# A change to a kernel

A Trainium2 kernel in raw Bass. Each change is traced through the code before it is run; then its result is given, and at the end why.

## The inputs

From the reference program:

~~~python
D_MODEL = 1024
BATCH = 1
SEQ = 256
DEPTH = 2
N_MEM = 256
D_MIX = D_MODEL
HGRN_DK = 128
HGRN_DV = 128
HGRN_WIDTH = D_MIX // 2
HGRN_HEADS = HGRN_WIDTH // HGRN_DV
HGRN_KW = HGRN_HEADS * HGRN_DK
FOX_DH = 64
FOX_WIDTH = D_MIX - HGRN_WIDTH
FOX_HEADS = FOX_WIDTH // FOX_DH
CHUNK = 64
Q_BLOCK = 128
D_FF = 2816
CROSS_HEADS = 4
CROSS_DH = D_MODEL // CROSS_HEADS
EPS = 1e-6
N_IN = 2 * HGRN_KW + 2 * HGRN_WIDTH + 3 * FOX_WIDTH + FOX_HEADS
HEAD_DIM = 64
ROPE_THETA = 500000.0
ROT_DIMS = HEAD_DIM // 4
NORM_EPS = 1e-6
MASK_BIG = 1e30
NSA_HEADS = 8
NSA_KV_GROUPS = 2
NSA_HPG = NSA_HEADS // NSA_KV_GROUPS
CMP_LEN = 32
CMP_STRIDE = 16
CMP_HIDDEN = 2 * HEAD_DIM
SEL_LEN = 64
SEL_TOPN = 16
SEL_LOCAL = 2
WIN_LEN = 512
DIL_HEADS = 8
DIL_PAIRS = ((128, 1), (512, 4), (2048, 16))
MLA_HEADS = 16
MLA_Q_RANK = 256
MLA_KV_RANK = 128
MLA_NOPE = 64
MLA_ROPE = 32
MLA_V = 64
NSA_Q_W = NSA_HEADS * HEAD_DIM
NSA_KV_W = NSA_KV_GROUPS * HEAD_DIM
NSA_GATE_W = 3 * NSA_HEADS
def setup_inputs(seed=0):
    out = dict(first_inputs(seed))
    for name, value in second_inputs(seed + 1).items():
        if name != "x":
            out[name + "_2"] = value
    return out
def setup_inputs(seed=0):
    import zlib
    import numpy as np
    out = dict(_drawn_inputs(seed))
    spreads = {}
    factors = {'cross_norm': 7.37,
     'mem_norm': 4.362,
     'ffn1_norm_2': 4.638,
     'ffn2_norm_2': 5.34,
     'mix_norm_2': 5.552,
     'nsa_cmp_pos_k_2': 8.0,
     'mla_q_norm_2': 8.0,
     'mla_kv_norm_2': 8.0,
     'final_norm_2': 8.08,
     'nsa_cmp_pos_v_2': 2.952}
    for name, (base, spread) in spreads.items():
        noise = np.random.default_rng([zlib.crc32(name.encode()), seed]).standard_normal(out[name].shape)
        drawn = base * np.exp(spread * noise) if base else spread * noise
        out[name] = jnp.asarray(drawn.astype(out[name].dtype))
    for name, factor in factors.items():
        out[name] = (out[name] * factor).astype(out[name].dtype)
    return out
~~~

## The kernel

This version passes the check below. Parts that the changes do not touch are left out, as marked.

~~~python
import numpy as np
import concourse.bass as bass
from concourse import mybir
F32 = mybir.dt.float32
F32R = mybir.dt.float32r
ALU = mybir.AluOpType
ACTF = mybir.ActivationFunctionType
AX = mybir.AxisListType
P = 128
D = 1024
S = 256
NT = S // P
KT = D // P
# ... lines 14 to 34 left out
SLOT = KT * 512
# ... lines 36 to 77 left out
class Signal:
    counting = True
    def __init__(self, nc, name, by=1):
        self.sem, self.by = nc.alloc_semaphore(name), by
        self.value, self.raised = {}, 0
    def __getitem__(self, key):
        return self.sem, self.value.get(key, 0) if Signal.counting else self.value[key]
    def tick(self, key):
        self.raised += self.by
        if Signal.counting:
            assert key not in self.value, key
            self.value[key] = self.raised
        assert self.value[key] == self.raised, key
        return self.sem, self.by
# ... lines 92 to 118 left out
def program(nc, a, c, out):
    def sb(name, shape):
        return nc.alloc_sbuf_tensor(name, shape, F32)
    psum = nc.alloc_psum_tensor("psum", [P, 8, 512], F32)
# ... lines 123 to 134 left out
    ARENA = 26 * 1024 + 256
# ... lines 136 to 142 left out
    arena, arena_r = place("arena", [P, ARENA])
    hT, heads_hi = place("heads_hi", [P, KT, S])
# ... lines 145 to 149 left out
    ring, ring_r = place("ring", [P, 2, SLOT])
    OUT_PARTS = ARENA - 4 * KT // 2 * 512
# ... lines 152 to 157 left out
    signals = []
    def signal(name, by=1):
        signals.append(Signal(nc, name, by))
        return signals[-1]
    x_in, mem_in, setup_in = signal("x_in", 16), signal("mem_in", 16), signal("setup_in", 16)
    mix_in, wide_in, stored = signal("mix_in", 16), signal("wide_in", 16), signal("stored", 16)
    ring_in = [signal(f"ring_in{s}", 16) for s in range(2)]
    gu_in = [signal(f"gu_in{s}", 16) for s in range(2)]
    dn_in = [signal(f"dn_in{s}", 16) for s in range(2)]
    x_new, squared, mean_square, rms, hat_done = (signal(n) for n in ("x_new", "squared", "mean_square", "rms", "hat_done"))
    turned, h_hi, h_lo, h_act, h_dve = (signal(n) for n in ("turned", "h_hi", "h_lo", "h_act", "h_dve"))
    gu_hi, gu_lo, dn_hi, dn_lo = (signal(n) for n in ("gu_hi", "gu_lo", "dn_hi", "dn_lo"))
    gu_done, gu_cross, gu_sum, dn_done = signal("gu_done"), signal("gu_cross"), signal("gu_sum"), signal("dn_done")
    gated, combined, hid_hi_done, hid_lo_done = (signal(n) for n in ("gated", "combined", "hid_hi", "hid_lo"))
    product, product_out = signal("product"), signal("product_out")
    mem_ready, mem_turned, mem_T = signal("mem_ready"), signal("mem_turned"), signal("mem_T")
    setup_pe, setup_act, setup_dve, setup_pool = (signal(f"setup_{n}") for n in ("pe", "act", "dve", "pool"))
    gates_act, gates_dve, keys_done, zeroed, head_rms = (signal(n) for n in ("gates_act", "gates_dve", "keys_done", "zeroed", "head_rms"))
    spread, spread_relu, spread_exp, spread_q, spread_sum = (signal(n) for n in ("spread", "spread_relu", "spread_exp", "spread_q", "spread_sum"))
    picked, diag_sum, diag_done = (signal(n) for n in ("picked", "diag_sum", "diag_done"))
    lin_scored, lin_added, lin_summed, lin_out = (signal(n) for n in ("lin_scored", "lin_added", "lin_summed", "lin_out"))
    oh_act, oh_done, fox_z, fox_u, fox_c = (signal(n) for n in ("oh_act", "oh_done", "fox_z", "fox_u", "fox_c"))
    scored, masked, biased, exped, summed, gate_in, scaled = (signal(n) for n in ("scored", "masked", "biased", "exped", "summed", "gate_in", "scaled"))
    prob_turned, prob_T, weighed = signal("prob_turned"), signal("prob_T"), signal("weighed")
# ... lines 182 to 187 stand in the diff
    even_pe, even_pos, even_gate, even_sig, even_hid = (signal(f"even_{n}") for n in ("pe", "pos", "gate", "sig", "hid"))
    even_kv, even_pc, even_exp = (signal(f"even_{n}") for n in ("kv", "pc", "exp"))
    mla_pe, kr_in = signal("mla_pe"), signal("kr_in")
    latent_sq, latent_mean, latent_rms, latent_hat, latent_act, latent_dve = (signal(f"latent_{n}") for n in ("sq", "mean", "rms", "hat", "act", "dve"))
    turn, cycle, emptied_by = [0], [8], [None] * 8
    def bank(PE, emptied, b=None):
        if b is None:
            b = turn[0] % cycle[0]
            turn[0] += 1
        if emptied_by[b]:
            PE.wait_ge(*emptied_by[b])
        emptied_by[b] = emptied
        return b
    FFN_NORM = (0, 3, 4, 7, 9, 11, 12, 14)
    MIX_NORM = lambda l: 4 * l + 1
    CROSS_NORM = lambda l: 4 * l + 2
    END1, EVEN_NORM, MLA_NORM, END2 = 8, 10, 13, 15
    gain_of = {}
    for l in range(DEPTH):
        for n, g in ((4 * l, 0), (4 * l + 1, 1), (4 * l + 2, 2), (4 * l + 3, 4)):
            gain_of[n] = lambda k, g=g, l=l: gains[:, g, l, k:k + 1]
        for n, g in ((FFN_NORM[4 + 2 * l], 5), ((EVEN_NORM, MLA_NORM)[l], 6), (FFN_NORM[5 + 2 * l], 7)):
            gain_of[n] = lambda k, g=g, l=l: gains[:, g, l, k:k + 1]
    ffn_w = [tuple(a[f"ffn{n}_w_{part}"][l] for part in ("gate", "up", "down")) for l in range(DEPTH) for n in (1, 2)]
# ... lines 212 to 233 left out
    def pe_turn(PE, n, emptied):
        for k0 in range(0, KT, 4):
            PE.wait_ge(*hat_done[n, 0])
            banks = [bank(PE, emptied(k)) for k in range(k0, k0 + 4)]
# ... lines 238 to 243 left out
    turned_at, product_at, misc_at, out_at, heads_at, score_at = {}, {}, {}, {}, {}, {}
    prob_at, mem_at, rot_at, diag_at, lin_at = {}, {}, {}, {}, {}
    def act_parts(ACT, n, hi):
        for k in range(KT):
            ACT.wait_ge(*turned[n, k])
            ACT.activation(hi[:, k, :], psum[:, turned_at[n, k], 0:S], ACTF.Copy,
                           scale=gain_of[n](k)).then_inc(*h_hi.tick((n, k)))
    def dve_parts(DVE, n, hi, lo):
        for k in range(KT):
            DVE.wait_ge(*h_hi[n, k])
            DVE.scalar_tensor_tensor(lo[:, k, :], psum[:, turned_at[n, k], 0:S], gain_of[n](k), hi[:, k, :].bitcast(F32),
                                     ALU.mult, ALU.subtract).then_inc(*h_lo.tick((n, k)))
    def act_plain(ACT, n):
        for k in range(0, KT, 2):
            ACT.wait_ge(*turned[n, k])
            ACT.activation(hT[:, k, :], psum[:, turned_at[n, k], 0:S], ACTF.Copy,
                           scale=gain_of[n](k)).then_inc(*h_act.tick((n, k)))
    def dve_plain(DVE, n):
        for k in range(1, KT, 2):
            DVE.wait_ge(*turned[n, k])
            DVE.tensor_scalar(hT[:, k, :], psum[:, turned_at[n, k], 0:S], gain_of[n](k), None,
# ... lines 265 to 269 left out
    LOADS += [("even", w) for w in ("kv", "w", "c", "qb", "kb", "vb", "wo0", "wo1")]
    LOADS += [("mla", w) for w in ("in", "uq", "wo0", "wo1")]
    slot_of = {name: n % 2 for n, name in enumerate(LOADS)}
    def weights(name, k, n, of=None):
        return (of or ring)[:, slot_of[name], 0:k * n].rearrange("p (k n) -> p k n", k=k)
    def sp_load(SP, name, src, emptied=None):
        if emptied:
            SP.wait_ge(*emptied)
        SP.dma_start(weights(name, src.shape[1], src.shape[2]), src).then_inc(*ring_in[slot_of[name]].tick(name))
    def loaded(name):
        return ring_in[slot_of[name]][name]
    take = carve(arena_r, ARENA)
# ... lines 282 to 321 left out
    def act_gu_hi(ACT, f, b, j):
        s = b % 2
        ACT.wait_ge(*gu_in[s][f, b, 1])
        ACT.activation(gu_hi_t[:, s, j, :], flat(gu_w[:, s, j, :, :]), ACTF.Copy).then_inc(*gu_hi.tick((f, b, j)))
    def dve_gu_lo(DVE, f, b, j):
        s = b % 2
        DVE.wait_ge(*gu_hi[f, b, j])
        DVE.tensor_tensor(gu_lo_t[:, s, j, :], flat(gu_w[:, s, j, :, :]), gu_hi_t[:, s, j, :].bitcast(F32),
                          ALU.subtract).then_inc(*gu_lo.tick((f, b, j)))
    def act_dn_hi(ACT, f, b):
        s = b % 2
        ACT.wait_ge(*dn_in[s][f, b])
        ACT.activation(dn_hi_t[:, s, :], dn_w[:, s, :], ACTF.Copy).then_inc(*dn_hi.tick((f, b)))
    def dve_dn_lo(DVE, f, b):
        s = b % 2
        DVE.wait_ge(*dn_hi[f, b])
        DVE.tensor_tensor(dn_lo_t[:, s, :], dn_w[:, s, :], dn_hi_t[:, s, :].bitcast(F32),
                          ALU.subtract).then_inc(*dn_lo.tick((f, b)))
# ... lines 340 to 349 left out
    def pe_ffn(PE, f):
# ... lines 351 to 353 left out
        for b in range(FB):
            s = b % 2
            for j in range(2):
                g = bank(PE, gu_sum[f, b], GU[s][j])
# ... lines 358 to 372 left out
    def pe_down(PE, f, b):
        s, last = b % 2, b == FB - 1
        if b == 0:
            for i in range(NT):
                for half in range(2):
                    bank(PE, x_new[FFN_NORM[f] + 1, i, half], ACC[2 * i + half])
        PE.wait_ge(*dn_lo[f, b])
        PE.wait_ge(*hid_lo_done[f, b])
        for i in range(NT):
            for p, (l, r) in enumerate(((hid_hi_t, dn_hi_t), (hid_hi_t, dn_lo_t), (hid_lo_t, dn_hi_t))):
# ... lines 383 to 390 left out
    def act_ffn(ACT, f):
# ... lines 392 to 396 left out
        for b in range(FB):
            s = b % 2
            ACT.wait_ge(*gu_done[f, b])
            ACT.activation(cross_t[:, s, :, :], psum[:, GU[s][0]:GU[s][1] + 1, S:2 * S], ACTF.Copy).then_inc(*gu_cross.tick((f, b)))
# ... lines 401 to 405 left out
            ACT.activation(hid_hi_t[:, s, :], hidden[:, s, :], ACTF.Copy).then_inc(*hid_hi_done.tick((f, b)))
# ... lines 407 to 414 left out
    def dve_ffn(DVE, f):
# ... lines 416 to 420 left out
        for b in range(FB):
# ... lines 422 to 430 left out
            DVE.tensor_tensor(hid_lo_t[:, s, :], hidden[:, s, :], hid_hi_t[:, s, :].bitcast(F32),
                              ALU.subtract).then_inc(*hid_lo_done.tick((f, b)))
# ... lines 433 to 445 left out
    def out_hi_part(at, ch):
        if at == MIX_PARTS and ch == 0:
            return flat(hat_r[:, :, :]).rearrange("p (k n) -> p k n", k=kc)
        return arena_r[:, at + ch * kc * 512:at + (ch + 1) * kc * 512].rearrange("p (k n) -> p k n", k=kc)
# ... lines 450 to 454 left out
    def out_chunk(st, ch, of=None):
        return weights(out_load(st, ch // 2), KT, 512, of)[:, (ch % 2) * kc:(ch % 2 + 1) * kc, :]
    def act_out_hi(ACT, st, at, ch):
        ACT.wait_ge(*loaded(out_load(st, ch // 2)))
        ACT.activation(out_hi_part(at, ch), out_chunk(st, ch), ACTF.Copy).then_inc(*out_hi.tick((st, ch)))
    def dve_out_lo(DVE, st, at, ch):
        DVE.wait_ge(*out_hi[st, ch])
        DVE.tensor_tensor(out_chunk(st, ch, ring_r), out_chunk(st, ch), out_hi_part(at, ch).bitcast(F32),
                          ALU.subtract).then_inc(*out_lo.tick((st, ch)))
    def pe_out(PE, st, n, at, ready, *between):
        for m, (i, ch) in enumerate(OUT_ORDER):
# ... lines 466 to 468 left out
            if ch % 2 == 0:
                out_at[st, i, half] = bank(PE, x_new[n, i, half], 2 * half + i)
            PE.wait_ge(*store_lo[st, ready[ch % 2]])
            PE.wait_ge(*out_lo[st, ch])
            for p, (h, w) in enumerate(((head_hi, out_hi_part(at, ch)), (head_hi, out_chunk(st, ch, ring_r)), (head_lo, out_hi_part(at, ch)))):
# ... lines 474 to 478 left out
    def act_out(ACT, n, next_ffn=None):
        for m, (i, ch) in enumerate(OUT_ORDER):
# ... lines 481 to 485 left out
    def dve_out(DVE, st, n, next_ffn=None):
        for m, (i, ch) in enumerate(OUT_ORDER):
# ... lines 488 to 503 left out
    def act_store(ACT, st, k, n, ready, gain=1.0):
        ACT.wait_ge(*ready)
        ACT.activation(head_hi(st, k, n), psum[:, heads_at[st, k], 0:n * S], ACTF.Copy, scale=gain).then_inc(*store_hi.tick((st, k)))
    def dve_store(DVE, st, k, n, gain=1.0):
        DVE.wait_ge(*store_hi[st, k])
        DVE.scalar_tensor_tensor(head_lo(st, k, n), psum[:, heads_at[st, k], 0:n * S], gain, head_hi(st, k, n).bitcast(F32),
                                 ALU.mult, ALU.subtract).then_inc(*store_lo.tick((st, k)))
# ... lines 511 to 515 left out
    def pe_pair_scores(PE, A, s, parts):
        banks = score_at[A, s] = [bank(PE, masked[A, s], s % 2 * 2 + e) for e in range(2)]
        for i, (at, w) in enumerate(SEGS):
# ... lines 519 to 525 left out
    def dve_pair_max(DVE, A, s, room, mask, scale):
# ... lines 527 to 530 left out
        for e in range(2):
            for i, (at, w) in enumerate(SEGS):
# ... lines 533 to 537 left out
    def act_pair_exp(ACT, A, s, room):
        r = s % 3
        ACT.wait_ge(*biased[A, s])
        for e in range(2):
            for i, (at, w) in enumerate(SEGS):
# ... lines 543 to 545 left out
    def dve_pair_diag(DVE, A, s, room, gate=None):
# ... lines 547 to 559 left out
    def pe_pair_turn(PE, A, s, room):
        r = s % 3
        banks = [bank(PE, prob_T[A, s], 4 + e) for e in range(2)]
# ... lines 563 to 568 left out
    def act_pair_T(ACT, A, s, room):
# ... lines 570 to 572 left out
        ACT.activation(room["pT"][:, s % 2], psum[:, 4:6, 0:W_PAIR], ACTF.Copy).then_inc(*prob_T.tick((A, s)))
    def pe_pair_weigh(PE, A, s, room, tile, v, first=True, last=True, more=None, b=6):
        PE.wait_ge(*prob_T[A, s])
        if first:
            heads_at[A, tile] = bank(PE, store_lo[A, tile], b)
# ... lines 578 to 587 left out
    def pe_project_T(PE, key, w, c0, m, src, emptied, norm=None, n_k=KT, b=None):
        b = product_at[key] = bank(PE, emptied, b)
# ... lines 590 to 593 left out
        t.then_inc(*product.tick(key))
    def pe_project_N(PE, key, w, c0, n, i, src, emptied, norm=None, b=None):
        b = product_at[key] = bank(PE, emptied, b)
        for k in range(KT):
            if norm is not None:
                PE.wait_ge(*plain_done(norm, k))
            t = PE.matmul(psum[:, b, 0:n], src[:, k, i * P:(i + 1) * P], w[:, k, c0:c0 + n], start=(k == 0), stop=(k == KT - 1))
        t.then_inc(*product.tick(key))
    def act_product(ACT, key, dst, m, n, fn=ACTF.Copy):
        ACT.wait_ge(*product[key])
        ACT.activation(dst, psum[0:m, product_at[key], 0:n], fn).then_inc(*product_out.tick(key))
    def pe_mem_turn(PE, l):
        PE.wait_ge(*mem_ready["hat"])
        for kt in range(KT):
            b = mem_at[l, kt] = bank(PE, mem_T[l, kt])
# ... lines 609 to 611 left out
    def act_mem_T(ACT, l):
        for kt in range(KT):
            ACT.wait_ge(*mem_turned[l, kt])
            ACT.activation(memT[:, kt, :], psum[:, mem_at[l, kt], 0:S], ACTF.Copy,
                           scale=gains[:, 3, l, kt:kt + 1]).then_inc(*mem_T.tick((l, kt)))
    def pe_mem_k(PE, l, n):
        w = (l, f"wk{n // 4}")
        PE.wait_ge(*mem_T[l, KT - 1])
        PE.wait_ge(*loaded(w))
        pe_project_T(PE, (l, "mk", n), weights(w, KT, 512), (n % 4) * P, P, memT, product_out[l, "mk", n])
    def pe_mem_v(PE, l, n, b=None):
        w = (l, f"wv{n // 2}")
        PE.wait_ge(*loaded(w))
        pe_project_N(PE, (l, "mv", n), weights(w, KT, 512), 0, 512, n % 2, memT, product_out[l, "mv", n], b=b)
# ... lines 626 to 655 left out
    fm_parts, fox_pick = arena_r[0:104, fox_at:fox_at + S], arena_r[0:104, fox_at + S:fox_at + S + 8]
# ... lines 657 to 669 left out
    def sp_hybrid(SP, l):
# ... lines 671 to 677 left out
        sp_load(SP, (l, "q"), part("q"), product[l, "mk", 3])
        sp_load(SP, (l, "hg"), part("hg"), product[l, "z", 3])
        sp_load(SP, (l, "vh"), part("vh"), product[l, "q", 3])
        sp_load(SP, (l, "vf"), part("vf"), product[l, "hg", 1])
        sp_load(SP, (l, "qf"), part("qf"), product[l, "vh", 1])
        sp_load(SP, (l, "kf"), part("kf"), product[l, "vf", 1])
        sp_load(SP, (l, "fg"), part("fg", HEADS_F), product[l, "qf", 3])
        sp_load(SP, (l, "wk1"), half("cross_wk", 1), product[l, "kf", 3])
        sp_load(SP, (l, "wv0"), half("cross_wv", 0), product[l, "fg", 0])
        sp_load(SP, (l, "wo0"), half("w_out", 0), product[l, "mk", 7])
        sp_load(SP, (l, "wo1"), half("w_out", 1), product[l, "mv", 1])
        sp_load(SP, (l, "wv1"), half("cross_wv", 1), out_done[("mix", l), 1, 1])
        sp_load(SP, (l, "wq0"), half("cross_wq", 0), out_done[("mix", l), 3, 1])
        sp_load(SP, (l, "wq1"), half("cross_wq", 1), product[l, "mv", 3])
        sp_load(SP, (l, "co0"), half("cross_wo", 0), product[l, "cq", 3])
        sp_load(SP, (l, "co1"), half("cross_wo", 1), product[l, "cq", 7])
        sp_ffn_start(SP, f + 1, weighed[("cross", l), CROSS_HEADS - 1])
        sp_ffn_split(SP, f + 1, 0)
    def pe_job(PE, l, part, j):
# ... lines 697 to 701 left out
        if j == 0:
            PE.wait_ge(*loaded((l, part)))
        emptied = fox_z[l] if part == "fg" else product_out[l, part, j]
        if part in ("vf", "vh", "hg"):
            pe_project_N(PE, (l, part, j), weights((l, part), KT, 512), 0, 512, j, hT, emptied, n)
        elif part == "fg":
            pe_project_T(PE, (l, part, j), weights((l, part), KT, HEADS_F), 0, HEADS_F, hT, emptied, n)
        else:
            pe_project_T(PE, (l, part, j), weights((l, part), KT, 512), j * P, P, hT, emptied, n)
    def pe_hybrid(PE, l):
# ... lines 712 to 720 left out
        for step in range(len(SPREAD) + 1):
# ... lines 722 to 733 left out
        PE.wait_ge(*product_out[l, "kf", 3])
# ... lines 735 to 739 left out
        for step in range(1, n_pairs + 1):
# ... lines 741 to 753 left out
    def pe_diagonal_sums(PE, l, s):
        r = s % 2
        b = diag_at[l, s] = bank(PE, picked[l, s], 6 + s % 2)
# ... lines 757 to 760 left out
    def pe_linear_scores(PE, l, h):
        b = lin_at[l, h] = bank(PE, lin_added[l, h], 4 + h % 2)
# ... lines 763 to 780 left out
    def pe_linear_sums(PE, l, h, b=None):
        dst, vs = aT[:, h % 2, :], slice(h * P, (h + 1) * P)
        PE.wait_ge(*lin_added[l, h])
        PE.wait_ge(*product_out[l, "vh", 1])
        b = lin_at[l, h, "out"] = bank(PE, lin_out[l, h], b)
# ... lines 786 to 789 left out
    def pe_linear_heads(PE, l):
        st = ("mix", l)
        PE.wait_ge(*oh_done[l, "scaled"])
        for k in range(0, HEADS_H, 2):
            b = heads_at[st, k] = bank(PE, store_lo[st, k], 6 + k // 2)
# ... lines 795 to 798 left out
    def act_job(ACT, l, part, j):
# ... lines 800 to 810 left out
        elif part in ("vf", "vh", "hg"):
            act_product(ACT, (l, part, j), {"vf": vf, "vh": vh, "hg": hg}[part][:, j, :], P, 512, ACTF.Silu if part == "hg" else ACTF.Copy)
        else:
            act_product(ACT, (l, part, j), {"z": hy_z, "q": hy_q, "qf": qf, "kf": kf}[part][:, j, :], P, S,
                        ACTF.Silu if part == "q" else ACTF.Copy)
    def act_hybrid(ACT, l):
# ... lines 817 to 824 left out
        ACT.wait_ge(*product_out[l, "z", 3])
        ACT.activation(flat(hy_u), flat(hy_z), ACTF.Abs).then_inc(*gates_act.tick((l, "abs")))
        ACT.wait_ge(*gates_act[l, "abs"])
        ACT.activation(flat(hy_u), flat(hy_u), ACTF.Exp, scale=-1.0).then_inc(*gates_act.tick((l, "exp")))
# ... lines 829 to 836 left out
        for dst, key in ((q1, "q1"), (q2, "q2")):
            ACT.wait_ge(*gates_dve[l, key])
            ACT.activation(flat(dst), flat(dst), ACTF.Exp).then_inc(*gates_act.tick((l, key)))
        for I in range(1, BL // CH):
# ... lines 841 to 849 left out
        for step in range(len(SPREAD)):
# ... lines 851 to 866 left out
        for step in range(1, n_pairs + 2):
# ... lines 868 to 881 left out
    def act_linear_out(ACT, l, h):
        ACT.wait_ge(*lin_summed[l, h])
        ACT.activation(oh[:, :, h * P:(h + 1) * P], psum[:, lin_at[l, h, "out"], 0:S].rearrange("p (i n) -> p i n", i=NT),
                       ACTF.Copy).then_inc(*lin_out.tick((l, h)))
# ... lines 886 to 888 left out
        ACT.activation(flat(xd), flat(xd), ACTF.Relu, scale=-1.0).then_inc(*spread_relu.tick((l, s)))
        ACT.wait_ge(*spread_relu[l, s])
        ACT.activation(flat(xd), flat(xd), ACTF.Exp, scale=-1.0).then_inc(*spread_exp.tick((l, s)))
    def dve_fox_logit(DVE, l):
        DVE.wait_ge(*product[l, "fg", 0])
        DVE.tensor_scalar(fz, psum[0:HEADS_F, product_at[l, "fg", 0], 0:S], fox_bias[:, l:l + 1], None, ALU.add).then_inc(*fox_z.tick(l))
    def dve_fox_gate(DVE, l):
        DVE.wait_ge(*fox_z[l])
        DVE.wait_ge(*fox_u[l, "ln"])
        DVE.scalar_tensor_tensor(fz, fz, 0.0, fu, ALU.min, ALU.subtract).then_inc(*fox_c.tick((l, "log")))
# ... lines 899 to 910 left out
        for e in range(2):
            t = DVE.scalar_tensor_tensor(fm_parts[e * HD + 32:e * HD + 32 + HEADS_F], fc, -float(DH_F) ** 0.5,
                                         fm_parts[0:HEADS_F].bitcast(F32), ALU.mult, ALU.subtract)
        t.then_inc(*fox_c.tick((l, "lo")))
    def dve_gates(DVE, l):
        oml = bc(lower[:, 1, l, :], HEADS_H, S)
        DVE.wait_ge(*product_out[l, "z", 3])
# ... lines 918 to 927 left out
    def dve_log_forget(DVE, l):
# ... lines 929 to 936 left out
        DVE.tensor_tensor(flat(t1), flat(hy_u), flat(t1), ALU.subtract).then_inc(*gates_dve.tick((l, "f3")))
# ... lines 938 to 943 left out
        DVE.tensor_tensor(flat(q2), flat(q2), flat(q1), ALU.subtract)
        DVE.tensor_tensor(flat(hy_z), flat(hy_z), flat(q1), ALU.subtract).then_inc(*gates_dve.tick((l, "z_ln")))
# ... lines 946 to 955 left out
        DVE.tensor_tensor(t2, g0[:, :, 1:S + 1], hy_z, ALU.subtract).then_inc(*gates_dve.tick((l, "gk")))
    def dve_decayed(DVE, l):
        for dst, n, key in ((q1, CH, "q1"), (q2, BL, "q2")):
            v4 = lambda ap: ap.rearrange("p h (c t) -> p h c t", t=n)
            DVE.tensor_tensor(v4(dst), v4(g0[:, :, 1:S + 1]), bc(g0[:, :, 0:S:n], HEADS_H, S // n, n),
                              ALU.subtract).then_inc(*gates_dve.tick((l, key)))
        gk = g0[:, :, 1:S + 1].rearrange("p h (c s) -> p h c s", s=BL)
        kk = hy_k.rearrange("p h (c s) -> p h c s", s=BL)
        for I in range(1, BL // CH):
            n = CH * I
            DVE.tensor_tensor(k1[:, :, :, I, 0:n], bc(g0[:, :, n:S:BL], HEADS_H, S // BL, n), gk[:, :, :, 0:n],
                              ALU.subtract).then_inc(*gates_dve.tick((l, "k1", I)))
        for cc, at in ((1, 0), (2, 64), (3, 192)):
            n = BL * cc
            t = DVE.tensor_tensor(k2[:, :, at:at + n], bc(g0[:, :, n:n + 1].rearrange("p h o -> p (h o)"), HEADS_H, n),
                                  g0[:, :, 1:n + 1], ALU.subtract)
        t.then_inc(*gates_dve.tick((l, "k2")))
        DVE.wait_ge(*product_out[l, "q", 3])
# ... lines 974 to 976 left out
        for I in range(1, BL // CH):
# ... lines 978 to 983 left out
    def dve_diagonal(DVE, l, s):
# ... lines 985 to 992 left out
        DVE.tensor_tensor(xds[:, s % 2], gq, gk, ALU.subtract).then_inc(*spread.tick((l, s)))
# ... lines 994 to 1013 left out
        for step in range(len(SPREAD) + 1):
# ... lines 1015 to 1052 left out
        for step in range(1, n_pairs + 2):
# ... lines 1054 to 1076 left out
    take = carve(arena, OUT_PARTS)
# ... lines 1078 to 1083 left out
    def cross_piece(l, p, of):
        return weights((l, f"wq{p // 4}"), KT, 512, of)[:, :, (p % 4) * P:(p % 4 + 1) * P]
    def piece_hi(p):
        return piece_room[:, (p + 2) % 3, :].rearrange("p (k n) -> p k n", k=KT)
    def act_piece(ACT, l, p):
        if p < PIECES:
            ACT.wait_ge(*loaded((l, f"wq{p // 4}")))
            if p >= 3:
                ACT.wait_ge(*product[l, "cq", p - 3])
            else:
                ACT.wait_ge(*(turned[CROSS_NORM(l), KT - 1] if p > 0 else squared[CROSS_NORM(l), 1, 1]))
            ACT.activation(piece_hi(p), cross_piece(l, p, ring), ACTF.Copy).then_inc(*cq_hi.tick((l, p)))
    def dve_piece(DVE, l, p):
        if p < PIECES:
            DVE.wait_ge(*cq_hi[l, p])
            DVE.tensor_tensor(cross_piece(l, p, ring_r), cross_piece(l, p, ring), piece_hi(p).bitcast(F32),
                              ALU.subtract).then_inc(*cq_lo.tick((l, p)))
    def pe_cross(PE, l):
# ... lines 1102 to 1120 left out
        pe_out(PE, st, FFN_NORM[2 * l + 1], OUT_PARTS, (2, 6), last_heads, lambda: pe_cross_weigh(PE, l, 3))
    def pe_cross_query(PE, l, p):
        n = CROSS_NORM(l)
        PE.wait_ge(*cq_lo[l, p])
        b = product_at[l, "cq", p] = bank(PE, product_out[l, "cq", p], 6 + p % 2)
        for ps, (w, h) in enumerate(((piece_hi(p), heads_hi), (piece_hi(p), heads_lo), (cross_piece(l, p, ring_r), heads_hi))):
# ... lines 1127 to 1130 left out
        t.then_inc(*product.tick((l, "cq", p)))
    def pe_cross_scores(PE, l, h):
        st = ("cross", l)
        PE.wait_ge(*product_out[l, "cq", 2 * h + 1])
        b = score_at[st, h] = bank(PE, exped[st, h], h)
# ... lines 1136 to 1140 left out
    def pe_cross_turn(PE, l, h):
        st = ("cross", l)
        PE.wait_ge(*scaled[st, h])
        b = prob_at[st, h] = bank(PE, prob_T[st, h], 4 + h % 2)
# ... lines 1145 to 1149 left out
    def pe_cross_weigh(PE, l, h):
        st = ("cross", l)
        PE.wait_ge(*prob_T[st, h])
        b = heads_at[st, 2 * h] = bank(PE, store_lo[st, 2 * h], CROSS_HEADS_AT[h])
# ... lines 1154 to 1166 left out
    def act_cross_T(ACT, l, h):
# ... lines 1168 to 1171 left out
        ACT.activation(cross_pT[:, h % 2, :], psum[:, prob_at[st, h], :], ACTF.Copy).then_inc(*prob_T.tick((st, h)))
    def act_cross(ACT, l):
# ... lines 1174 to 1180 left out
        for p in range(PIECES):
# ... lines 1182 to 1185 left out
            if p == 6:
                act_cross_T(ACT, l, 0)
                act_out_hi(ACT, st, OUT_PARTS, 0)
# ... lines 1189 to 1193 left out
        act_out_hi(ACT, st, OUT_PARTS, 1)
# ... lines 1195 to 1197 left out
        for ch in (2, 3):
            act_out_hi(ACT, st, OUT_PARTS, ch)
# ... lines 1200 to 1216 left out
    def dve_cross(DVE, l):
# ... lines 1218 to 1227 left out
        dve_out_lo(DVE, st, OUT_PARTS, 0)
# ... lines 1229 to 1233 left out
        dve_out_lo(DVE, st, OUT_PARTS, 1)
        dve_store(DVE, st, 4, 2)
        dve_store(DVE, st, 6, 2)
        for ch in (2, 3):
            dve_out_lo(DVE, st, OUT_PARTS, ch)
# ... lines 1239 to 1241 left out
    def act_rotate(ACT, key, rows, ready, room):
        ACT.wait_ge(*ready)
        ACT.activation(room[0:rows, 0, :], psum[0:rows, product_at[key], 0:S], ACTF.Copy).then_inc(*rot_raw.tick(key))
    def pe_rotate(PE, key, rows, room, swap, b=None):
        b = rot_at[key] = bank(PE, rot_part[key], b)
        PE.wait_ge(*rot_raw[key])
        PE.matmul(psum[0:rows, b, 0:S], swap, room[0:rows, 0, :], start=True, stop=True).then_inc(*rot_swapped.tick(key))
    def dve_rotate(DVE, key, rows, room, dst, cos, sin):
        DVE.wait_ge(*rot_raw[key])
        DVE.tensor_tensor(dst, room[0:rows, 0, :], cos, ALU.mult)
        DVE.wait_ge(*rot_swapped[key])
        DVE.tensor_tensor(room[0:rows, 1, :], psum[0:rows, rot_at[key], 0:S], sin, ALU.mult).then_inc(*rot_part.tick(key))
        DVE.wait_ge(*rot_part[key])
        DVE.tensor_tensor(dst, dst, room[0:rows, 1, :], ALU.add).then_inc(*rot_done.tick(key))
    take = carve(arena, OUT_PARTS)
# ... lines 1257 to 1259 left out
    vsw, vb = take(NT, 256), take(NT, 512)
# ... lines 1261 to 1283 left out
    tmp_of = {key: ev_tmp[m % 3] for m, key in enumerate(ROTATED)}
    EV_LATER = [(name, j) for name in ("qb", "kb") for j in range(4)] + [("vb", 0), ("vb", 1)]
    LATER_BANK = 7
    EV_STEPS = [(j, br) for j in range(4) for br in (1, 2)] + [(j, 0) for j in range(4)]
    EV_SCALE = float(HD) ** -0.5
    cmp_w = weights(("even", "c"), 32, P)
    ev_parts = arena_r[:, OUT_PARTS + KT * 512:OUT_PARTS + 2 * KT * 512].rearrange("p (c k n) -> p c k n", c=2, k=KT)
    EV_SPLIT = [("vc", 0), ("ks", 0), ("kw", 0)] + [(name, j) for name in ("qa", "qb", "kb") for j in range(4)]
    EV_COLUMN = {("vc", 0): P, ("ks", 0): 2 * P, ("kw", 0): 0}
    def ev_weight(p, ring_of, arena_of):
        name, j = EV_SPLIT[p]
        c0 = EV_COLUMN.get((name, j), j * P)
        if name == "qa":
            w = arena_of[:, OUT_PARTS:OUT_PARTS + KT * 512].rearrange("p (k n) -> p k n", k=KT)
        else:
            load, n = {"vc": ("kv", 512), "ks": ("kv", 512), "kw": ("w", 280)}.get(name, (name, 512))
            w = weights(("even", load), KT, n, ring_of)
        return w[:, :, c0:c0 + P]
    def ev_loaded(p):
# ... lines 1303 to 1305 left out
        return loaded(("even", {"vc": "kv", "ks": "kv", "kw": "w"}.get(name, name)))
    def ev_key(p):
        return ("even", "vc") if EV_SPLIT[p][0] == "vc" else ("even",) + EV_SPLIT[p]
    def act_ev_piece(ACT, p):
        ACT.wait_ge(*ev_loaded(p))
        if p >= 3:
            ACT.wait_ge(*product[ev_key(p - 3)])
        else:
            ACT.wait_ge(*(turned[EVEN_NORM, KT - 1] if p > 0 else squared[EVEN_NORM, 1, 1]))
        ACT.activation(piece_hi(p), ev_weight(p, ring, arena), ACTF.Copy).then_inc(*ev_hi.tick(p))
    def dve_ev_piece(DVE, p):
        DVE.wait_ge(*ev_hi[p])
        DVE.tensor_tensor(ev_weight(p, ring_r, arena_r), ev_weight(p, ring, arena), piece_hi(p).bitcast(F32),
                          ALU.subtract).then_inc(*ev_lo.tick(p))
    def act_ev_tokens(ACT):
        for k in range(KT):
            ACT.wait_ge(*plain_done(EVEN_NORM, k))
        ACT.activation(ev_parts[:, 0, :, :], hT[:, :, :], ACTF.Copy).then_inc(*ev_hi.tick("tokens"))
    def dve_ev_tokens(DVE):
        DVE.wait_ge(*ev_hi["tokens"])
        DVE.tensor_tensor(ev_parts[:, 1, :, :], hT[:, :, :], ev_parts[:, 0, :, :].bitcast(F32), ALU.subtract).then_inc(*ev_lo.tick("tokens"))
    def ev_passes(p):
        w_hi, w_lo = piece_hi(p), ev_weight(p, ring_r, arena_r)
        return [(w[:, k, :], ev_parts[:, c, k, :], n) for n, (w, c) in enumerate(((w_hi, 0), (w_hi, 1), (w_lo, 0))) for k in range(KT)]
    def pe_ev_split(PE, name, j, emptied, b=None, between=None):
        p = EV_SPLIT.index((name, j))
        key = ev_key(p)
# ... lines 1333 to 1335 left out
        b = product_at[key] = bank(PE, emptied, b)
        passes = ev_passes(p)
        for n, (w, h, _) in enumerate(passes):
# ... lines 1339 to 1341 left out
        t.then_inc(*product.tick(key))
    def sp_even(SP):
# ... lines 1344 to 1351 left out
        for j, name in enumerate(("nsa_cmp_pos_k_2", "nsa_cmp_pos_v_2")):
            for half in range(2):
                SP.dma_start(posr[0:CMP_LEN, j, half * HD:(half + 1) * HD], a[name][0]).then_inc(*mix_in.tick(("even", "pos", j, half)))
        SP.dma_start(arena[:, OUT_PARTS:OUT_PARTS + KT * 512].rearrange("p (k n) -> p k n", k=KT),
                     w_in[:, :, 0:512]).then_inc(*qa_in.tick("even"))
        SP.wait_ge(*product["even", "vs", 1])
        for j, name in enumerate(("k", "v")):
# ... lines 1359 to 1361 left out
        sp_load(SP, ("even", "vb"), w_in[:, :, 2328:2840], product["even", "qb", 3])
        sp_load(SP, ("even", "wo0"), by_rows(a["ev_w_out_2"][0])[:, :, 0:512], product["even", "kb", 3])
        sp_load(SP, ("even", "wo1"), by_rows(a["ev_w_out_2"][0])[:, :, 512:1024], product["even", "vb", 1])
        sp_ffn_start(SP, 5)
        sp_ffn_split(SP, 5, 0)
    def pe_even_qa_compress(PE, j, m):
# ... lines 1368 to 1370 left out
        c = misc_at[name] = bank(PE, even_hid[m])
# ... lines 1372 to 1378 left out
    def pe_even_rotated(PE, name, j, load, c0, last=None):
        key = "even", name, j
        if j == 0:
            PE.wait_ge(*loaded(("even", load[0])))
        pe_project_T(PE, key, weights(("even", load[0]), KT, load[1]), c0, P, hT, rot_raw[key], EVEN_NORM)
        if last:
            pe_rotate(PE, last, P, tmp_of[last[1:]], ev_swap)
    def pe_even(PE):
        n = EVEN_NORM
        pe_turn(PE, n, lambda k: plain_done(n, k))
        kv, wg = weights(("even", "kv"), KT, 512), weights(("even", "w"), KT, 280)
        pe_even_rotated(PE, "kc", 0, ("kv", 512), 0)
        pe_ev_split(PE, "vc", 0, product_out["even", "vc"])
        PE.wait_ge(*mix_in["even", "pos", 1, 1])
        for j in range(2):
            b = misc_at["pos", j] = bank(PE, even_pos[j])
# ... lines 1395 to 1397 left out
        for i in range(NT):
            pe_project_N(PE, ("even", "vs", i), kv, 3 * P, P, i, hT, product_out["even", "vs", i], n)
        pe_ev_split(PE, "kw", 0, rot_raw["even", "kw", 0])
        pe_rotate(PE, ("even", "ks", 0), P, tmp_of["ks", 0], ev_swap)
        for i in range(NT):
            pe_project_N(PE, ("even", "vw", i), wg, P, P + 24, i, hT, even_gate[i], n)
# ... lines 1404 to 1412 left out
        b = misc_at["kcd"] = bank(PE, even_kv["kcd"])
        PE.matmul(psum[0:HD, b, 0:2 * NCMP], w2[:, 0, :], flat(ev_hid[:, 0, :, :]), start=True, stop=True).then_inc(*even_pe.tick("kcd"))
        b = misc_at["vcn"] = bank(PE, even_kv["vcn"])
# ... lines 1416 to 1420 left out
        for odd in range(2):
            b = misc_at["pc", odd] = bank(PE, even_pc["raw", odd])
# ... lines 1423 to 1426 left out
                    t = PE.matmul(psum[:, b, o:o + NCMP], ev_qa[r, j, i * P:(i + 1) * P], kcd[r, j // 2, :], start=True, stop=True,
                                  skip_group_check=True)
            t.then_inc(*even_pe.tick(("pc", odd)))
        pe_even_pair_scores(PE, 0)
        for m in range(2):
            pe_even_later(PE, m)
            pe_even_later_rotate(PE, m)
        PE.wait_ge(*even_pc["gated", 0])
        for h2 in range(4):
            b = misc_at["pcT", h2] = bank(PE, pc_T[h2], 4 + h2 % 2)
            for hh in range(2):
                for i in range(NT):
                    t = PE.transpose(psum[0:NCMP, b, hh * S + i * P:hh * S + (i + 1) * P], pc4[:, i, 2 * h2 + hh, :], ident[:, :])
            t.then_inc(*even_pe.tick(("pcT", h2)))
        n_steps = len(EV_STEPS)
        for step in range(n_steps + 1):
            m = step + 1 if 1 <= step and step + 1 < len(EV_LATER) else None
            if step + 1 < n_steps:
                pe_even_pair_scores(PE, step + 1)
            if m:
                pe_even_later(PE, m)
            if step >= 2:
                pe_even_weigh(PE, step - 2)
            if m:
                pe_even_later_rotate(PE, m)
# ... lines 1452 to 1463 stand in the diff
        name, j = EV_LATER[m]
        if name != "vb":
            pe_rotate(PE, ("even", name, j), P, tmp_of[name, j], ev_swap, LATER_BANK)
    def pe_even_pair_scores(PE, s):
        j, br = EV_STEPS[s]
        if s == 0:
            PE.wait_ge(*doubled["kw", 0])
        if s == 8:
            PE.wait_ge(*rot_done["even", "kb", 3])
        keys = (ksd, kwd)[br - 1][:, j // 2, :] if br else ev_kb[:, j, :]
        pe_pair_scores(PE, "even", s, lambda e: [((ev_qa if br else ev_qb)[e * HD:(e + 1) * HD, j, :], keys[e * HD:(e + 1) * HD, :])])
    def pe_even_weigh(PE, u):
        j, br = EV_STEPS[u]
        if u == 0:
            PE.wait_ge(*product_out["even", "vw", 1])
            PE.wait_ge(*even_kv["vcn"])
            PE.wait_ge(*pc_T[3])
        if u == 8:
            PE.wait_ge(*product_out["even", "vb", 1])
        if br:
            v0 = (br - 1) * P + j // 2 * HD
            pe_pair_weigh(PE, "even", u, even_room, j, lambda e, kt: vsw[:, kt, v0:v0 + HD], br == 1, br == 2,
                          (lambda e: (vcn[0:NCMP, j // 2, :], pcT[0:NCMP, 2 * j + e, :])) if br == 1 else None)
        else:
            pe_pair_weigh(PE, "even", u, even_room, 4 + j, lambda e, kt: vb[:, kt, (2 * j + e) * HD:(2 * j + e + 1) * HD], b=6 + j % 2)
    def act_even_raw(ACT, name, j):
# ... lines 1490 to 1492 left out
        act_rotate(ACT, ("even", name, j), P, product["even", name, j], tmp_of[name, j])
    def act_even(ACT):
# ... lines 1495 to 1511 left out
            act_product(ACT, ("even", "vw", i), vsw[:, i, P:2 * P], P, P)
        for i in range(NT):
            ACT.activation(ev_gates[:, i, :], psum[:, product_at["even", "vw", i], P:P + 24], ACTF.Exp, scale=-1.0).then_inc(*even_gate.tick(i))
        act_even_raw(ACT, "qa", 0)
        act_ev_piece(ACT, 6)
        act_even_raw(ACT, "qa", 1)
        for j, name in enumerate(("ck", "cv")):
            act_even_raw(ACT, "qa", j + 2)
            ACT.wait_ge(*even_pe[name])
            ACT.activation(flat(ev_hid[:, j, :, :]), psum[:, misc_at[name], 0:2 * NCMP], ACTF.Silu).then_inc(*even_hid.tick(j))
        for p in (7, 8):
            act_ev_piece(ACT, p)
        ACT.wait_ge(*even_pc["less", 0])
        ACT.activation(flat(pc), flat(pc), ACTF.Exp).then_inc(*even_exp.tick(0))
        for m in range(2):
            act_ev_piece(ACT, 9 + m)
            act_even_later(ACT, m)
        for h2 in range(4):
            ACT.wait_ge(*even_pe["pcT", h2])
            ACT.activation(flat(pcT[0:NCMP, 2 * h2:2 * h2 + 2, :]), psum[0:NCMP, misc_at["pcT", h2], :], ACTF.Copy).then_inc(*pc_T.tick(h2))
        for step in range(len(EV_STEPS) + 2):
            if step < len(EV_STEPS):
                act_pair_exp(ACT, "even", step, even_room)
            if 1 <= step and step + 1 < len(EV_LATER):
# ... lines 1536 to 1541 stand in the diff
                act_out_hi(ACT, "even", OUT_PARTS, 0)
            if 1 <= step <= len(EV_STEPS):
                act_pair_T(ACT, "even", step - 1, even_room)
            if step == len(EV_STEPS):
                act_out_hi(ACT, "even", OUT_PARTS, 1)
        for ch in (2, 3):
            act_out_hi(ACT, "even", OUT_PARTS, ch)
        act_out(ACT, FFN_NORM[5], 5)
    def act_even_later(ACT, m):
        name, j = EV_LATER[m]
        if name == "vb":
            act_product(ACT, ("even", "vb", j), vb[:, j, :], P, 512)
        else:
            act_even_raw(ACT, name, j)
    def even_tile(u):
        j, br = EV_STEPS[u]
        return j if br else 4 + j
    def dve_even_rotate(DVE, name, j):
        dve_rotate(DVE, ("even", name, j), P, tmp_of[name, j], rot_dst[name, j], ev_cos, ev_sin)
    def dve_doubled(DVE, name, dst, src, ready):
        DVE.wait_ge(*ready)
        for g in range(2):
            for half in range(2):
                t = DVE.tensor_copy(dst[half * HD:(half + 1) * HD, g, :], src[g * HD:(g + 1) * HD, :])
        t.then_inc(*doubled.tick((name, 0)))
# ... lines 1567 to 1577 left out
    def dve_even(DVE):
# ... lines 1579 to 1591 left out
        dve_doubled(DVE, "vc", kvc[:, 1, :, :], ev_raw[:, 1, :], product_out["even", "vc"])
# ... lines 1593 to 1626 left out
        DVE.tensor_tensor(pc, pc, bc(pcs, NT * 8, NCMP), ALU.subtract).then_inc(*even_pc.tick(("less", 0)))
# ... lines 1628 to 1631 left out
        DVE.wait_ge(*even_pc["seen", 0])
        DVE.tensor_reduce(pcs, pc, AX.X, ALU.add).then_inc(*even_pc.tick(("sum", 0)))
        DVE.wait_ge(*even_pc["sum", 0])
        DVE.scalar_tensor_tensor(pci, pcs, 0.0, pcs, ALU.is_equal, ALU.add).then_inc(*even_pc.tick(("safe", 0)))
        DVE.wait_ge(*even_pc["safe", 0])
        DVE.reciprocal(pci, pci).then_inc(*even_pc.tick(("inv", 0)))
        DVE.wait_ge(*even_pc["inv", 0])
        pi3 = pci.rearrange("p (i h) -> p i h", i=NT)
        DVE.tensor_tensor(pi3, pi3, gate_of[:, :, :, 0], ALU.mult).then_inc(*even_pc.tick(("gate", 0)))
        DVE.wait_ge(*even_pc["gate", 0])
        DVE.tensor_tensor(pc, pc, bc(pci, NT * 8, NCMP), ALU.mult).then_inc(*even_pc.tick(("gated", 0)))
        for m in range(2):
            dve_ev_piece(DVE, 9 + m)
            dve_even_rotate(DVE, *EV_LATER[m])
        DVE.tensor_scalar(flat(dilated), flat(dilated), 1.0 / EV_SCALE, None, ALU.mult).then_inc(*even_sig.tick("dilated"))
        DVE.wait_ge(*even_sig["dilated"])
        for step in range(len(EV_STEPS) + 2):
            if step < len(EV_STEPS):
                dve_pair_max(DVE, "even", step, even_room, ev_causal if EV_STEPS[step][1] else dilated, EV_SCALE)
            if 1 <= step <= len(EV_STEPS):
                j, br = EV_STEPS[step - 1]
                dve_pair_diag(DVE, "even", step - 1, even_room,
                              gate_of[:, :, 2 * j:2 * j + 2, br].rearrange("p i e -> p e i") if br else None)
            if 1 <= step and step + 10 < len(EV_SPLIT):
# ... lines 1656 to 1661 stand in the diff
                dve_out_lo(DVE, "even", OUT_PARTS, 0)
            if step == len(EV_STEPS):
                dve_out_lo(DVE, "even", OUT_PARTS, 1)
        for ch in (2, 3):
            dve_out_lo(DVE, "even", OUT_PARTS, ch)
        dve_out(DVE, "even", FFN_NORM[5], 5)
    def pool_even(POOL):
        pool_norm(POOL, FFN_NORM[5])
    take = carve(arena, OUT_PARTS)
    ml_cos, ml_sin, ml_swap = take(S), take(S), take(P)
    ml_mask = take(NT, S)
    ml_tmp = [take(2, S) for _ in range(2)]
    cn = take(NT, 416)
    ch_hat = take(NT, 384)
    cT = take(3, S)
    kr = take(S)
    kr_n = take(NT, 4, MLA_ROPE)
    NQ = 4
    ml_kq = take(NQ, 2, S)
    ml_qr = take(4, S)
    vn = take(NT, D)
    wkv = take(MLA_H * (MLA_NOPE + MLA_V))
    mla_room = pair_room(take)
    ML_SCALE = float(MLA_QK) ** -0.5
# ... lines 1686 to 1688 left out
    def sp_mla(SP):
# ... lines 1690 to 1694 left out
        sp_load(SP, ("mla", "wo0"), w_out[:, :, 0:512], product["mla", "in", 1])
        sp_load(SP, ("mla", "wo1"), w_out[:, :, 512:1024], product["mla", "kq", ML_PAIRS - 1])
        sp_ffn_start(SP, 7)
        sp_ffn_split(SP, 7, 0)
    def pe_mla_rope(PE, g):
        w = weights(("mla", "uq"), 2, MLA_H * MLA_QK)
        b = product_at["mla", "rope", g] = bank(PE, rot_raw["mla", "rope", g], LATER_BANK)
# ... lines 1702 to 1704 left out
        t.then_inc(*product.tick(("mla", "rope", g)))
    def pe_mla_kq(PE, s):
        w = weights(("mla", "uq"), 2, MLA_H * MLA_QK)
        b = product_at["mla", "kq", s] = bank(PE, product_out["mla", "kq", s], LATER_BANK)
# ... lines 1709 to 1711 left out
        t.then_inc(*product.tick(("mla", "kq", s)))
    def pe_mla_v(PE, half):
        for i in range(NT):
            b = product_at["mla", "v", half, i] = bank(PE, product_out["mla", "v", half, i], 2 + 2 * half + i)
            v0 = MLA_H * MLA_NOPE + half * 512
            PE.matmul(psum[:, b, :], cT[:, 2, i * P:(i + 1) * P], wkv[:, v0:v0 + 512], start=True, stop=True).then_inc(*product.tick(("mla", "v", half, i)))
    def pe_mla(PE):
        n = MLA_NORM
        pe_turn(PE, n, lambda k: plain_done(n, k))
        PE.wait_ge(*loaded(("mla", "in")))
        for i in range(NT):
            pe_project_N(PE, ("mla", "in", i), weights(("mla", "in"), KT, 416), 0, 416, i, hT, product_out["mla", "in", i], n)
        banks = [bank(PE, latent_done(k)) for k in range(3)]
        PE.wait_ge(*latent_hat[0])
        for k, b in enumerate(banks):
            PE.transpose(psum[:, b, 0:P], ch_hat[:, 0, k * P:(k + 1) * P], ident[:, :])
        PE.wait_ge(*latent_hat[1])
        for k, b in enumerate(banks):
# ... lines 1730 to 1732 left out
        b = product_at["mla", "kr"] = bank(PE, rot_raw["mla", "kr"])
# ... lines 1734 to 1738 left out
        PE.wait_ge(*loaded(("mla", "uq")))
        PE.wait_ge(*latent_done(2))
        PE.wait_ge(*latent_done(1))
        for step in range(-3, ML_PAIRS + 1):
# ... lines 1743 to 1745 left out
            if 0 <= s < ML_PAIRS:
                PE.wait_ge(*product_out["mla", "kq", s])
# ... lines 1748 to 1760 left out
            if step + 2 < ML_PAIRS and step % 2 == 0:
                pe_rotate(PE, ("mla", "rope", step // 2 + 1), P, ml_tmp[step // 2 % 2], ml_swap, LATER_BANK)
        pe_out(PE, "mla", FFN_NORM[7], OUT_PARTS, (3, 7), lambda: pe_mla_weigh(PE, ML_PAIRS - 1))
    def pe_mla_weigh(PE, s):
        if s == 0:
            PE.wait_ge(*product_out["mla", "v", 1, 1])
        pe_pair_weigh(PE, "mla", s, mla_room, s, lambda e, kt: vn[:, kt, (2 * s + e) * HD:(2 * s + e + 1) * HD])
    def act_mla(ACT):
# ... lines 1769 to 1773 left out
        ACT.wait_ge(*product_out["mla", "in", 1])
# ... lines 1775 to 1778 left out
        for k in (0, 2):
            ACT.wait_ge(*mla_pe["latent", k])
            ACT.activation(cT[:, k, :], psum[:, misc_at["latent", k], 0:S], ACTF.Copy, scale=small[:, 10 + k:11 + k]).then_inc(*latent_act.tick(k))
        act_rotate(ACT, ("mla", "kr"), P, mla_pe["kr"], ml_tmp[0])
        for step in range(-3, ML_PAIRS + 2):
            s = step + 3
            if s < ML_PAIRS and s % 2 == 0:
# ... lines 1786 to 1788 left out
                act_rotate(ACT, ("mla", "rope", g), P, product["mla", "rope", g], ml_tmp[(g + 1) % 2])
# ... lines 1790 to 1798 left out
            if step in (1, 2, ML_PAIRS):
                act_out_hi(ACT, "mla", OUT_PARTS, (1, 2, ML_PAIRS).index(step))
# ... lines 1801 to 1804 left out
        act_out_hi(ACT, "mla", OUT_PARTS, 3)
        act_out(ACT, FFN_NORM[7], 7)
    def dve_mla(DVE):
# ... lines 1808 to 1823 left out
        for step in range(-3, ML_PAIRS + 2):
# ... lines 1825 to 1831 left out
            if step in (1, 2, ML_PAIRS):
                dve_out_lo(DVE, "mla", OUT_PARTS, (1, 2, ML_PAIRS).index(step))
            if step >= 2:
                dve_store(DVE, "mla", step - 2, 1)
        dve_out_lo(DVE, "mla", OUT_PARTS, 3)
# ... lines 1837 to 1841 left out
    sm, gr = ring[:, 0, 0:P], ring[:, 0, P:2 * P]
    memraw = ring[:, 1, 0:NT * D].rearrange("p (i d) -> p i d", i=NT)
    rows_of = lambda ap: ap.rearrange("l (k p) -> (l k) p", p=P)
    e0, e1, mxv = (stat[:, 40 + 4 * j:44 + 4 * j] for j in range(3))
    def sp_setup(SP):
        SP.dma_start(x[:, :, :], a["x"][0].rearrange("(i p) d -> p i d", p=P)).then_inc(*x_in.tick("x"))
        SP.dma_start(ident[:, :], c["ident"]).then_inc(*setup_in.tick("ident"))
        for n, name in enumerate(("ffn1_norm", "mix_norm", "cross_norm", "mem_norm", "ffn2_norm", "ffn1_norm_2", "mix_norm_2", "ffn2_norm_2")):
# ... lines 1850 to 1856 left out
    def pe_setup(PE):
        PE.wait_ge(*setup_in["fox_bias", DEPTH - 1])
        b = misc_at["gains"] = bank(PE, setup_act["gains"])
        PE.transpose(psum[:, b, 0:P], gr, ident[:, :]).then_inc(*setup_pe.tick("gains"))
        b = misc_at["small"] = bank(PE, setup_dve["small"])
        PE.transpose(psum[:, b, 0:13], sm[0:13], ident[0:13, 0:13]).then_inc(*setup_pe.tick("small"))
    def act_setup(ACT):
# ... lines 1864 to 1871 left out
        ACT.activation(gains[:, :, :, :].rearrange("p n l k -> p (n l k)"), psum[:, misc_at["gains"], 0:P],
                       ACTF.Copy).then_inc(*setup_act.tick("gains"))
# ... lines 1874 to 1877 left out
    def dve_setup(DVE):
# ... lines 1879 to 1891 left out
        DVE.tensor_tensor(e0, small[:, 2:6], mxv, ALU.subtract)
        DVE.tensor_tensor(e1, small[:, 6:10], mxv, ALU.subtract).then_inc(*setup_dve.tick("less"))
# ... lines 1894 to 1902 left out
        DVE.tensor_tensor(lower[:, 0, 0, :], e0, e0, ALU.subtract).then_inc(*setup_dve.tick("lb0"))
        DVE.wait_ge(*setup_dve["lb0"])
        DVE.tensor_tensor(lower[:, 0, 1, :], e1, e0, ALU.subtract).then_inc(*setup_dve.tick("lb"))
# ... lines 1906 to 2055 left out
~~~

## The check

Each version is built for the chip and then run in the instruction-level simulator with its race detector on. The run must end, and the outputs must be finite and agree with the reference within bounds. A version can fail by a data race, a semaphore race, a deadlock, NaN or inf, wrong values, a read of memory that it has not written, or a refusal by the build. The simulator fills memory that was never written with NaN and refuses most reads of bytes that still belong to an earlier tile.

## Change 1, to the kernel above

~~~diff
--- before.py
+++ after.py
@@ -182,6 +182,7 @@
     heads_turned, store_hi, store_lo = signal("heads_turned"), signal("store_hi"), signal("store_lo")
     out_hi, out_lo, out_done = (signal(n) for n in ("out_hi", "out_lo", "out_done"))
     cq_hi, cq_lo = signal("cq_hi"), signal("cq_lo")
+    vb_hi, vb_lo = signal("vb_hi"), signal("vb_lo")
     ev_hi, ev_lo, qa_in = signal("ev_hi"), signal("ev_lo"), signal("qa_in", 16)
     rot_raw, rot_swapped, rot_part, rot_done = (signal(n) for n in ("rot_raw", "rot_swapped", "rot_part", "rot_done"))
     doubled, cut, pc_T = signal("doubled"), signal("cut"), signal("pc_T")
@@ -1452,12 +1453,30 @@
             if step >= 1:
                 pe_pair_turn(PE, "even", step - 1, even_room)
         pe_out(PE, "even", FFN_NORM[5], OUT_PARTS, (3, 7), lambda: pe_even_weigh(PE, n_steps - 1))
+    vb_hi_t = arena_r[:, OUT_PARTS + KT * 512:OUT_PARTS + 2 * KT * 512].rearrange("p (k n) -> p k n", k=KT)
+    def vb_weight(c, of):
+        return weights(("even", "vb"), KT, 512, of)[:, :, c * P:(c + 1) * P]
+    def act_vb_piece(ACT, c):
+        ACT.wait_ge(*loaded(("even", "vb")))
+        ACT.activation(vb_hi_t[:, :, c * P:(c + 1) * P], vb_weight(c, ring), ACTF.Copy).then_inc(*vb_hi.tick(c))
+    def dve_vb_piece(DVE, c):
+        DVE.wait_ge(*vb_hi[c])
+        DVE.tensor_tensor(vb_weight(c, ring_r), vb_weight(c, ring), vb_hi_t[:, :, c * P:(c + 1) * P].bitcast(F32),
+                          ALU.subtract).then_inc(*vb_lo.tick(c))
+    def pe_vb(PE, j):
+        key = "even", "vb", j
+        PE.wait_ge(*vb_lo[3])
+        b = product_at[key] = bank(PE, product_out[key], LATER_BANK)
+        w_lo = weights(("even", "vb"), KT, 512, ring_r)
+        for m, (c, w) in enumerate(((0, vb_hi_t), (1, vb_hi_t), (0, w_lo))):
+            for k in range(KT):
+                t = PE.matmul(psum[:, b, :], ev_parts[:, c, k, j * P:(j + 1) * P], w[:, k, :], start=(m == 0 and k == 0),
+                              stop=(m == 2 and k == KT - 1))
+        t.then_inc(*product.tick(key))
     def pe_even_later(PE, m):
         name, j = EV_LATER[m]
         if name == "vb":
-            if j == 0:
-                PE.wait_ge(*loaded(("even", "vb")))
-            pe_project_N(PE, ("even", "vb", j), weights(("even", "vb"), KT, 512), 0, 512, j, hT, product_out["even", "vb", j], b=LATER_BANK)
+            pe_vb(PE, j)
         else:
             pe_ev_split(PE, name, j, rot_raw["even", name, j], LATER_BANK)
     def pe_even_later_rotate(PE, m):
@@ -1536,6 +1555,9 @@
                 if step + 10 < len(EV_SPLIT):
                     act_ev_piece(ACT, step + 10)
                 act_even_later(ACT, step + 1)
+            if step in (5, 6):
+                for c in range(2 * step - 10, 2 * step - 8):
+                    act_vb_piece(ACT, c)
             if step >= 2 and EV_STEPS[step - 2][1] != 1:
                 act_store(ACT, "even", even_tile(step - 2), 1, weighed["even", step - 2])
             if step == 8:
@@ -1656,6 +1678,9 @@
                 dve_ev_piece(DVE, step + 10)
             if 1 <= step and step + 1 < len(EV_LATER) and EV_LATER[step + 1][0] != "vb":
                 dve_even_rotate(DVE, *EV_LATER[step + 1])
+            if step in (5, 6):
+                for c in range(2 * step - 10, 2 * step - 8):
+                    dve_vb_piece(DVE, c)
             if step >= 2 and EV_STEPS[step - 2][1] != 1:
                 dve_store(DVE, "even", even_tile(step - 2), 1)
             if step == 8:
~~~

### Trace

1. The hunks in order.
   - Hunk 1 adds signals `vb_hi` and `vb_lo`, each with step 1.
   - Hunk 2 adds `vb_hi_t` in `arena_r` at `OUT_PARTS + KT * 512`, plus `vb_weight`, `act_vb_piece`, `dve_vb_piece` and `pe_vb`. `pe_even_later` now calls `pe_vb` in place of one-pass `pe_project_N`, and `PE.wait_ge(*loaded(("even", "vb")))` goes. PSUM bank 7 is still used.
   - Hunk 3 issues ACT pieces 0, 1 at step 5 and 2, 3 at step 6.
   - Hunk 4 issues the DVE pieces at the same steps.

2. Signals first. `vb_hi.tick(c)` is raised only by ACT in order c = 0, 1, 2, 3, giving values 1, 2, 3, 4; `vb_lo.tick(c)` likewise only by DVE. `2 * step - 10` is 0 at step 5 and 2 at step 6, with upper ends 2 and 4, so each key is raised once. `PE.wait_ge(*vb_lo[3])` waits for 4, which only the fourth DVE piece supplies. No ambiguity between increments.

3. Is the removed load wait covered? `act_vb_piece` waits for `loaded(("even", "vb"))`; DVE waits for `vb_hi[c]`, PE for `vb_lo[3]`. The chain covers it. The load waits for `product["even", "qb", 3]`, whose slot it reuses: LOADS alternate, so qb and vb share one slot and kb has the other. `wo0` takes kb's slot after `product["even", "kb", 3]`, and `wo1` takes vb's slot after `product["even", "vb", 1]`, the last PE read of the low weights. The ring side is ordered.

4. Does anything form a cycle? `EV_LATER` is qb 0-3 (m 0-3), kb 0-3 (m 4-7), vb 0-1 (m 8, 9). PE at step s runs m = s + 1, so qb 3 is at step 2, kb 2 at step 5, kb 3 at step 6, vb 0 at step 7. ACT at step 5 needs the vb load, which needs qb 3 from PE step 2. DVE needs ACT's piece. PE at step 7 needs DVE's step 6. ACT at step 6 runs `act_even_later(ACT, 7)`, needing kb 3 from PE step 6, which does not depend on any vb piece. No wait runs backwards.

5. Operands. `vb_weight(c, ring)` is [128, 8, 128] in SBUF, as is the slice of `vb_hi_t`. The matmul moves `w[:, k, :]` of 512 columns, stationary `ev_parts[:, c, k, j * P:(j + 1) * P]` of 128, output one bank of 512 fp32, which is one 2 KiB bank as the Trainium skill's PSUM page requires. Start occurs at m = 0, k = 0 and stop at m = 2, k = 7: 24 matmuls, a correct group. Bank 7's former reader is waited for by `bank`.

6. Where does `vb_hi_t` lie? With KT = 8 it is `arena_r[:, OUT_PARTS + 4096:OUT_PARTS + 8192]`. The existing `ev_parts` is `arena_r[:, OUT_PARTS + KT * 512:OUT_PARTS + 2 * KT * 512].rearrange("p (c k n) -> p c k n", c=2, k=KT)`: the same elements, 4096 to 8191 past `OUT_PARTS`, with n = 256. These hold the high and low token parts, written by `act_ev_tokens` and `dve_ev_tokens`. The two names share every byte.

7. Which bytes does piece 0 write? Columns 0:128 of each k row of 512, so offsets k*512 to k*512 + 127 for k = 0..7. Offsets 0-127 are `ev_parts[:, 0, 0, 0:128]`; 512-639 are `ev_parts[:, 0, 2, 0:128]`; 2048-2175 are `ev_parts[:, 1, 0, 0:128]`. Piece 1 writes offsets k*512 + 128 to k*512 + 255, the second half of the same token blocks. After pieces 2 and 3 all 4096 elements are weights.

8. Are the tokens still needed when ACT writes? At PE step 6 `pe_even_later(PE, 7)` runs `pe_ev_split` for kb 3, and `ev_passes` supplies `ev_parts[:, c, k, :]` for c = 0 and 1 and every k. ACT's pieces 0 and 1 are issued in ACT step 5, directly after `act_even_later(ACT, 6)`, which waits for the product of kb 2, not of kb 3.

9. Could something order those writes after kb 3's reads? ACT's waits in its step 5 up to piece 0 are: `biased["even", 5]`, from scores 5, issued by PE at step 4; `rot_done["even", "qb", 3]`, from DVE step 2; the product of kb 2, from PE step 5; and the vb load, gated by qb 3. None needs PE step 6. So ACT can write before kb 3 finishes or starts.

10. Could something order the reads after the writes instead? Before kb 3 PE waits for the step-7 scores' bank, freed by `masked["even", 5]`, which DVE raises early in its step 5, before its vb pieces; for bank 7, freed by `rot_raw["even", "kb", 2]` or, after the rotation of kb 2, `rot_part["even", "kb", 2]`, both raised before the respective engine's vb pieces; and for split piece 14, made at step 4. `pe_even_weigh(PE, 4)`, whose `prob_T["even", 4]` follows ACT's pieces, comes after kb 3 in PE step 6. Lines 1333-1335 are left out, but no old line can name `vb_hi` or `vb_lo`, and the later ACT signal of that step is `prob_T["even", 4]`, first printed as awaited by the weighing. Neither direction is ordered.

11. The pair is therefore an ACT write and a PE read of the same SBUF bytes with no semaphore between them. The Trainium skill's overview states that the engines run in parallel and synchronise only through semaphores, and calls unsynchronised access to the same memory a hazard.

12. What of `pe_vb` itself? It takes the stationary operand from `ev_parts` after `vb_lo[3]`, hence after all four pieces. Token parts are gone: it multiplies vb weights by vb weights. For c = 0, `ev_parts[:, 0, 0, 0:128]` is `vb_hi_t[:, 0, 0:128]`. That gives finite wrong `vb` on every schedule. The accesses here are ordered, so this second fault shows only in the output comparison.

13. The other region users: `act_out_hi` chunk 0 at step 8 and chunk 1 at step 12 sit at offsets 0-2047 and 2048-4095 (kc taken as 4, as `out_chunk` implies). Chunks 2 and 3 reach 4096-8191 only after the loop, where vb 1's product has been consumed by `act_even_later` at step 8. No further overlap fault.

14. Ranking. Two faults come from one aliasing: the unordered write of vb pieces 0 and 1 against kb 3's token reads, and the destroyed tokens in `pe_vb`. The missing order exists regardless of timing, occurs earlier in the program, and the race detector is on, so it should stop the run before any output is compared. The forecast is a data race over `ev_parts`, with wrong values behind it.

Verdict before the run: it fails with a data race (chance of passing: 2 in 100).

### Result

The version failed with a data race.

~~~text
RaceCondition: Single-core race (core 0)
READ(arena_r_50) without proper synchronization with prior op WRITE(arena_r_50) which is Activation instruction #1154, but this READ is only synchronized with Activation instructions through #1153.
Prior Instruction I-15975 : ACT Activation wait:S[ring_in1]>=336 out=[dt.float32r@arena_r_50_set+22784:[[26880, 128], [512, 8], [1, 128]]] in=[dt.float32@ring_63_set+4096:[[8192, 128], [512, 8], [1, 128]], 0, 1, 0] func=ActivationFunctionType.Copy  update:S[vb_hi]++1
Current Instruction I-9310 :  PE Matmult wait:S[rot_part]>=14 out=[dt.float32@psum_set+3584:[[4096, 128], [1, 256]]] in=[dt.float32r@arena_r_50_set+22784:[[26880, 128], [1, 256]], dt.float32r@piece_room_r_62_set+1024:[[3072, 128], [1, 128]]] start_tensor_calc=True stop_tensor_calc=False tile_size=(128, 128) tile_position=(0, 0) 
~~~

## Trying a fix

Steps 6 and 8 to 10 found it: Activation #1154, updating `vb_hi`, writes at 22784 = `OUT_PARTS` (18688) + 4096; the Matmult into bank 7 (3584 / 512) reads tokens there unordered. `vb_hi_t` needs 4096 elements off `ev_parts`; the consumed `qa` weights' room is also free until chunk 0.

~~~diff
--- before.py
+++ after.py
@@ -1454,5 +1454,5 @@
                 pe_pair_turn(PE, "even", step - 1, even_room)
         pe_out(PE, "even", FFN_NORM[5], OUT_PARTS, (3, 7), lambda: pe_even_weigh(PE, n_steps - 1))
-    vb_hi_t = arena_r[:, OUT_PARTS + KT * 512:OUT_PARTS + 2 * KT * 512].rearrange("p (k n) -> p k n", k=KT)
+    vb_hi_t = arena_r[:, OUT_PARTS:OUT_PARTS + KT * 512].rearrange("p (k n) -> p k n", k=KT)
     def vb_weight(c, of):
         return weights(("even", "vb"), KT, 512, of)[:, :, c * P:(c + 1) * P]
~~~

The token parts now survive through `pe_vb`, so both faults of the alias go. ACT has waited for the last `qa` product before it writes the new room, and for the product of vb 1 before `act_out_hi` chunk 0 reuses it at step 8. No space or count is added. Left-out lines may hide another user of that room, but chunk 0 already needs it late in the loop, so a pass is likely. Chance of passing: 90 in 100.

The patched version passed the check.

The pass confirms that the three-pass `vb` split fits the check once `vb_hi_t` has the consumed qa room; the patched version was not run on a chip. The patch cures the fault: the race and the overwritten tokens go together. It adds no wait and gives up no part of the change. The second fault never showed in a run of its own, so that it would have spoiled the outputs is read from the code; the pass, which compares the outputs, agrees with its cure.

## Why change 1 failed

The deciding rule is in the overview of the Trainium skill: engines are ordered only by semaphores. Before the change, PE took the vb weights straight from the ring, and the printed writes over the tokens' room, `act_out_hi` chunks 2 and 3, came after the loop. A chip could be harmed too: kb 3 may read weights as tokens, and `pe_vb` certainly reads overwritten tokens (not run).

The trace in hindsight. The forecast was right. Steps 6 to 10 decided it: one address range under two names, with kb 3's read unordered against vb piece 0. One sentence of step 10 is incomplete: it calls `prob_T["even", 4]` the later ACT signal of that step, but `EV_STEPS[3]` is (1, 2), so `act_store` in ACT step 5 also raises `store_hi` after vb pieces 0 and 1. The DVE `store_lo` that follows it is awaited by `pe_pair_weigh`, in PE step 6 after kb 3, so the conclusion stands. The message settles step 10's open choice for bank 7: the wait is `rot_part`, at 14. It also settles the doubt about left-out lines 1333-1335, since PE's knowledge of ACT stops at #1153. Step 13 rested on kc taken as 4, whose definition is left out.

To carry over. When a change carves a new buffer out of a shared arena by offset, compute its range, compare it with every older view of those elements, and find the last read of each overlapping view against the first new write, including reads the new code itself makes.
